# A change to a kernel

A Trainium2 kernel in Tile for eight cores. Each change is traced through the code before it is run; then its result is given, and at the end why.

## The inputs

From the reference program:

~~~python
D_MODEL = 1024
BATCH = 1
SEQ = 512
DEPTH = 2
GRID_W = 64
CTX_LEN = 256
Q_BLOCK = 128
ROPE_BASE = 10000.0
EPS = 1e-6
A_HEADS = 4
A_HD = 64
A_VD = 2 * A_HD
B_HEADS = 8
B_NOPE = 64
B_ROPE = 32
B_QK = B_NOPE + B_ROPE
B_VD = 64
B_QLORA = 384
B_KVLORA = 256
POOL_WINDOWS = (2, 4, 8, 16)
POOL_GROUP = 128
C_WIDTH = len(POOL_WINDOWS) * POOL_GROUP
D_WIDTH = 512
N_BRANCH = 4
BRANCH_W = 512
D_FF = 4 * D_MODEL
IN_SIZES = (2 * A_HEADS * A_HD, 2 * A_HEADS * A_HD, A_HEADS * A_VD,
            B_QLORA, B_KVLORA, B_ROPE,
            C_WIDTH,
            D_WIDTH, D_WIDTH, D_WIDTH,
            N_BRANCH * D_MODEL)
D_IN = sum(IN_SIZES)
kernel_name = 'hybrid_parallel_gated_diffusion_block'
_drawn_inputs = setup_float32
def setup_float32(seed: int = 0) -> dict:
    key = jax.random.key(0)
    ks = jax.random.split(key, 26)
    f32 = jnp.float32
    def nrm(k, shape, scale):
        return jax.random.normal(k, shape, f32) * scale
    def gain(k, shape, noise=0.05):
        return 1.0 + nrm(k, shape, noise)
    return {
        'x': nrm(ks[0], (BATCH, SEQ, D_MODEL), 1.0),
        'c': nrm(ks[1], (BATCH, D_MODEL), 1.0),
        'ctx': nrm(ks[2], (BATCH, CTX_LEN, D_MODEL), 1.0),
        'c_ctx': nrm(ks[3], (D_MODEL,), 1.0),
        'w_mod': nrm(ks[4], (DEPTH, D_MODEL, 6 * D_MODEL), D_MODEL ** -0.5),
        'b_mod': nrm(ks[5], (DEPTH, 6 * D_MODEL), 0.02),
        'g_norm1': gain(ks[6], (DEPTH, D_MODEL)),
        'g_norm2': gain(ks[7], (DEPTH, D_MODEL)),
        'w_in': nrm(ks[8], (DEPTH, D_MODEL, D_IN), D_MODEL ** -0.5),
        'gq_a': gain(ks[9], (DEPTH, A_HD)),
        'gk_a': gain(ks[10], (DEPTH, A_HD)),
        'lam_a': nrm(ks[11], (DEPTH, 4, A_HD), 0.1),
        'g_sub_a': gain(ks[12], (DEPTH, A_VD)),
        'g_cq': gain(ks[13], (DEPTH, B_QLORA)),
        'w_uq': nrm(ks[14], (DEPTH, B_QLORA, B_HEADS * B_QK), B_QLORA ** -0.5),
        'g_ckv': gain(ks[15], (DEPTH, B_KVLORA)),
        'w_ukv': nrm(ks[16], (DEPTH, B_KVLORA, B_HEADS * (B_NOPE + B_VD)), B_KVLORA ** -0.5),
        'gq_b': gain(ks[17], (DEPTH, B_QK)),
        'gk_b': gain(ks[18], (DEPTH, B_QK)),
        'w_pool': nrm(ks[19], (DEPTH, len(POOL_WINDOWS), POOL_GROUP, POOL_GROUP), POOL_GROUP ** -0.5),
        's_pool': gain(ks[20], (DEPTH, C_WIDTH), 0.1),
        'w_conv': nrm(ks[21], (DEPTH, 3, D_WIDTH), 3 ** -0.5),
        'w_branch': nrm(ks[22], (DEPTH, N_BRANCH, BRANCH_W, D_MODEL), BRANCH_W ** -0.5),
        'w_o': nrm(ks[23], (DEPTH, D_MODEL, D_MODEL), D_MODEL ** -0.5),
        'w_ff1': nrm(ks[24], (DEPTH, D_MODEL, D_FF), D_MODEL ** -0.5),
        'w_ff2': nrm(ks[25], (DEPTH, D_FF, D_MODEL), D_FF ** -0.5),
    }
def setup_float32(seed=0):
    import zlib
    import numpy as np
    out = dict(_drawn_inputs(seed))
    spreads = {}
    factors = {'gq_a': 8.0,
     'gk_a': 8.0,
     'lam_a': 3.855,
     'g_sub_a': 4.611,
     'g_cq': 8.0,
     'g_ckv': 8.0,
     'gq_b': 8.0,
     'gk_b': 8.0}
    for name, (base, spread) in spreads.items():
        noise = np.random.default_rng([zlib.crc32(name.encode()), seed]).standard_normal(out[name].shape)
        drawn = base * np.exp(spread * noise) if base else spread * noise
        out[name] = jnp.asarray(drawn.astype(out[name].dtype))
    for name, factor in factors.items():
        out[name] = (out[name] * factor).astype(out[name].dtype)
    return out
def setup_inputs():
    return {k: jnp.asarray(v).astype(jnp.bfloat16) for k, v in setup_float32(0).items()}
~~~

## The kernel

This version passes the check below. Parts that the changes do not touch are left out, as marked.

~~~python
import math
import numpy as np
import concourse.bass as bass
from concourse import mybir
from concourse.kernels.custom_comms import mesh
F32 = mybir.dt.float32
F16 = mybir.dt.float16
BF16 = mybir.dt.bfloat16
ACT = mybir.ActivationFunctionType
ALU = mybir.AluOpType
AX = mybir.AxisListType
G8 = [list(range(8))]
# ... lines 13 to 47 left out
def _bands():
    out = np.zeros((8, 128, 5, 128), np.float32)
    for c in range(8):
        w = 2 << (c // 2)
        h = w // 2
        def block(s_len, t0_src, t0_dst):
            m = np.zeros((128, 128), np.float64)
            for j in range(128):
                t = t0_dst + j
                lo, hi = max(0, t - h), min(s_len, t + h)
                for i in range(128):
                    tt = t0_src + i
# ... lines 60 to 70 left out
def kernel(tc, ins, outs):
    nc = tc.nc
    V, S, P, T = nc.vector, nc.scalar, nc.gpsimd, nc.tensor
# ... lines 74 to 79 left out
    with contextlib.ExitStack() as st:
# ... lines 81 to 83 left out
        tp_ = st.enter_context(tc.sbuf_pool(name="tmp", bufs=2))
        t1_ = st.enter_context(tc.sbuf_pool(name="tmp1", bufs=1))
        sm = st.enter_context(tc.sbuf_pool(name="small", bufs=3))
# ... lines 87 to 95 left out
        def tpt():
            return pt.tile([128, 1024], F16, tag="tp", name="tp")
        def tps():
            return pt.tile([128, 512], F32, tag="tp", name="tps")
        def kp(a):
            return a.rearrange("(k p) n -> p k n", p=128)
        def load_mod(l, W, eng, dep=None):
# ... lines 103 to 122 left out
        def load_qkv(l, W, eng, a, b, step=4):
            src = kp(ins["w_in"][l])
            for k in range(0, 8, step):
                eng.dma_start(out=W["qkv"][:, k:k + step, a:b], in_=src[:, k:k + step, a:b])
        def load_p1_small(l, W):
            gb = ap.tile([96, 960], BF16, tag="gb", name="gb")
            o = 0
            for n, w in (("gk_a", 64), ("gq_a", 64), ("gq_b", 96), ("gk_b", 96), ("g_cq", 384), ("g_ckv", 256)):
                nc.sync.dma_start(out=gb[:, o:o + w], in_=ins[n][l].partition_broadcast(96))
                o += w
            W["gb"] = gb
            lamt = ap.tile([128, 256], BF16, tag="lam", name="lamt")
            nc.sync.dma_start(out=lamt[:], in_=ins["lam_a"][l].rearrange("a b -> (a b)").partition_broadcast(128))
            W["lam"] = lamt
            gs = ap.tile([128, 1], BF16, tag="gs", name="gs")
            nc.sync.dma_start(out=gs[:], in_=ins["g_sub_a"][l].unsqueeze(1))
            W["gs"] = gs
        def load_u(l, W, eng, dep=None):
            wu = ap.tile([128, 4352], BF16, tag="R8", name="wu")
            if dep is not None:
                P.tensor_copy(wu[0:1, 0:1], dep)
            wuq = wu[:, 0:2304].rearrange("p (k n) -> p k n", k=3)
            wukv = wu[:, 2304:4352].rearrange("p (k n) -> p k n", k=2)
            eng.dma_start(out=wuq, in_=kp(ins["w_uq"][l]))
            eng.dma_start(out=wukv, in_=kp(ins["w_ukv"][l]))
            W["uq"], W["ukv"] = wuq, wukv
        def load_p2(l, W, eng, part):
            src = kp(ins["w_in"][l])
# ... lines 151 to 159 left out
        def load_p2_small(l, W):
            wpl = ap.tile([128, 64], BF16, tag="wpool", name="wpool")
            nc.sync.dma_start(out=wpl[:], in_=ins["w_pool"][l, 0])
            W["pool"] = wpl
            spl = ap.tile([64, 1], BF16, tag="spool", name="spool")
            nc.sync.dma_start(out=spl[:], in_=ins["s_pool"][l, bass.ds(pid * 64, 64)].unsqueeze(1), allow_slow_non_contiguous=True)
            W["spool"] = spl
            wcv = ap.tile([128, 3], BF16, tag="wconv", name="wconv")
            nc.sync.dma_start(out=wcv[64:128, :], in_=ins["w_conv"][l].rearrange("a c -> c a"), allow_slow_non_contiguous=True)
            W["conv"] = wcv
        def load_br(l, W, eng):
            wbr = ins["w_branch"][l]
            wbA = ap.tile([128, 4, 128], BF16, tag="wbA", name="wbA")
            eng.dma_start(out=wbA[:], in_=wbr[0].rearrange("(k p) d -> p k d", p=128))
            wbB = ap.tile([128, 4, 128], BF16, tag="wbB", name="wbB")
            eng.dma_start(out=wbB[:], in_=wbr[1].rearrange("(k p) d -> p k d", p=128))
            wbC = ap.tile([128, 8, 128], BF16, tag="wbC", name="wbC")
            eng.dma_start(out=wbC[0:64], in_=wbr[2].rearrange("(k p) d -> p k d", p=64))
            eng.dma_start(out=wbC[64:128], in_=wbr[3].rearrange("(k p) d -> p k d", p=64))
            W["bA"], W["bB"], W["bC"] = wbA, wbB, wbC
# ... lines 180 to 194 left out
        W, Wn = {}, {}
# ... lines 196 to 203 left out
        ident = cp.tile([128, 128], F16, name="ident")
# ... lines 205 to 222 left out
        def rstd_act(out, src, parts, g, scale, mid=None):
# ... lines 224 to 226 left out
        def mods_own(W):
# ... lines 228 to 236 left out
            V.tensor_tensor(msum[:], mown[:], pvv[:, :, :, 1], ALU.add)
            V.tensor_tensor(mown[:], msum[:], W["bmod"][:].unsqueeze(2).to_broadcast([128, 6, 2]), ALU.add)
            return mown
        def mods_gather(l, W, mown):
            mg = ap.tile([128, 8, 12], F32, tag="mg%d" % l, name="mg")
            mesh.tile_mesh_allgather_device(tc, mg[:], mown[:].rearrange("p i b -> p (i b)"), "R p f -> S p R f", replica_groups=G8)
            mv = mg[:].rearrange("p r f -> p (r f)").rearrange("p (a k b) -> p a k b", a=6, b=2)
            AB = ap.tile([128, 2, 8, 2], F32, tag="AB%d" % l, name="AB")
            for z, i in ((0, 1), (1, 4)):
                tmp = sm.tile([128, 8, 2], F32, tag="ab_t", name="ab_t")
                V.tensor_scalar(tmp[:], mv[:, i], 1.0, None, ALU.add)
                V.tensor_tensor(AB[:, z], tmp[:], W["gn"][:, z, :].unsqueeze(2).to_broadcast([128, 8, 2]), ALU.mult)
            return mv, AB
        def layer_gt(mv, z, gt):
            i = (2, 5)[z]
            rep = t1_.tile([128, 8, 96], F16, tag="xn", name="mrep")
            sc = (0.5, 1.0)[z]
            P.tensor_scalar(rep[:, :, 0:64], mv[:, i, :, 0:1].to_broadcast([128, 8, 64]), sc, None, ALU.mult)
            P.tensor_scalar(rep[:, :, 64:96], mv[:, i, :, 1:2].to_broadcast([128, 8, 32]), sc, None, ALU.mult)
            pg = big("C")
            for k in range(8):
                T.matmul(pg[0:96, k * 128:(k + 1) * 128], lhsT=rep[:, k, :], rhs=ident[:], start=True, stop=True)
# ... lines 259 to 269 stand in the diff
        def modulate16(xt, rstd, mv, AB, z, sh, nt, hT, hx=None, after=None):
# ... lines 271 to 290 stand in the diff
                V.tensor_copy(hx[:], hT[:, :, 0:64])
        mown = mods_own(W)
        mods = [None, None]
        mods[0] = mods_gather(0, W, mown)
        def gate_load(dst, dep):
            P.tensor_copy(dst, dep)
        gate_load(W["qkv"][0:1, 4, 1536:1537], mods[0][1][0:1, 0, 0, 0:1])
# ... lines 298 to 301 left out
        load_p1_small(0, W)
        xres = None
        for l in range(2):
            L0 = l == 0
            lam_init = 0.8 - 0.6 * math.exp(-0.3 * l)
            nt = 96 if L0 else 64
            NT = 768 if L0 else 512
            ntile = 6 if L0 else 4
            nhl = 2 if L0 else 1
            mv, AB = mods[l]
            gb = W["gb"]
            ident96 = ident[0:96, 0:96]
            hT = ap.tile([128, 8, 96], F16, tag="hT", name="hT")
            hg = ap.tile([128, 8, 8 * nt], F16, tag="R16", name="hg")
            hLo = hx = None
            if L0:
                rs = row_rstd([x0[:, 0:512], x0[:, 512:1024]], 96)
# ... lines 319 to 323 left out
                ph = big("C")
                pv = ph[:].rearrange("p (k c) -> p k c", k=8)
                for k in range(8):
                    T.matmul(pv[:, k, 0:96], lhsT=x0[:, k * 128:(k + 1) * 128], rhs=dhi[:], start=True, stop=False)
                    T.matmul(pv[:, k, 0:96], lhsT=x0[:, k * 128:(k + 1) * 128], rhs=dlo[:], start=False, stop=True)
                for k0 in (0, 4):
                    ks = slice(k0, k0 + 4)
                    t = tp_.tile([128, 4, 96], F32, tag="h0_t", name="h0_t")
                    for a, b, c in ((0, 64, 0), (64, 96, 1)):
                        n = b - a
                        V.tensor_tensor(t[:, :, a:b], pv[:, ks, a:b], AB[:, 0, ks, c:c + 1].to_broadcast([128, 4, n]), ALU.mult)
                        V.tensor_tensor(t[:, :, a:b], t[:, :, a:b], mv[:, 0, ks, c:c + 1].to_broadcast([128, 4, n]), ALU.add)
                    S.copy(hT[:, ks, :], t[:])
                    (P if k0 == 0 else V).tensor_tensor(hLo[:, ks, :], t[:], hT[:, ks, :], ALU.subtract)
                mesh.tile_mesh_allgather_device(tc, hg[:], hT[:].rearrange("p k c -> p (k c)"), "R p f -> S p R f", replica_groups=G8)
                load_p2(0, W, nc.sync, 0)
                load_qkv(0, W, nc.sync, 1024, 1536, 4)
                load_u(0, W, nc.sync)
                load_p2(0, W, nc.sync, 1)
                load_p2_small(0, W)
                load_br(0, W, nc.sync)
# ... lines 345 to 351 stand in the diff
            hgv = hg[:].rearrange("p r (k c) -> p r k c", k=8)
            C2 = ap.tile([96, 2, 64], F32, tag="C2", name="C2")
            S2 = ap.tile([96, 2, 64], F32, tag="S2", name="S2")
            gb2 = gb[:, 0:128].rearrange("p (z d) -> p z d", z=2)
            P.tensor_tensor(C2[:], rope[:, 0:64].unsqueeze(1).to_broadcast([96, 2, 64]), gb2, ALU.mult)
            P.tensor_tensor(S2[:, :, 0:32], rope[:, 64:96].unsqueeze(1).to_broadcast([96, 2, 32]), gb2[:, :, 32:64], ALU.mult)
            P.tensor_tensor(S2[:, :, 32:64], rope[:, 96:128].unsqueeze(1).to_broadcast([96, 2, 32]), gb2[:, :, 0:32], ALU.mult)
            CB = ap.tile([96, 2, 32], F32, tag="CB", name="CB")
            SB = ap.tile([96, 2, 32], F32, tag="SB", name="SB")
# ... lines 361 to 369 left out
            ls = sm.tile([128, 2], F32, tag="lams", name="lams")
            V.reduce_sum(ls[:], lp[:], AX.X)
            le = sm.tile([128, 2], F32, tag="lame", name="lame")
# ... lines 373 to 380 left out
            def own_proj(ps, a, b, lo):
                n = b - a
                for k in range(8):
                    T.matmul(ps[0:96, 0:n], lhsT=hT[:, k, :], rhs=wq[:, k, a:b], start=(k == 0), stop=(k == 7 and not lo))
                if lo:
                    for k in range(8):
                        T.matmul(ps[0:96, 0:n], lhsT=hLo[:, k, :], rhs=wq[:, k, a:b], start=False, stop=(k == 7))
            def colproj(ps, c0, c1, po=0):
                m = c1 - c0
                for k in range(8):
                    T.matmul(ps[po:po + m, 0:512], lhsT=w2[:, k, c0:c1], rhs=hgv[:, :, k, 0:64], start=(k == 0), stop=(k == 7))
                    if L0:
                        T.matmul(ps[po:po + m, 512:768], lhsT=w2[:, k, c0:c1], rhs=hgv[:, :, k, 64:96], start=(k == 0), stop=(k == 7))
            if L0:
                QA, KA, EA = 0, 96, 480
                QB, KB, EB = 0, 192, 576
            else:
                QA, KA, EA = 0, 32, 128
                QB, KB, EB = 0, 64, 256
            exsA = ap.tile([128, 8, EA], F16, tag="e1a", name="exsA")
            exsB = ap.tile([96, 8, EB], F16, tag="e1b", name="exsB")
            vs = ap.tile([96, 8, 256], F16, tag="vsh2", name="vs")
# ... lines 403 to 408 stand in the diff
            p2 = big("B")
            own_proj(p2[:, 0:512], O_KA, O_KA + 512, L0)
            own_proj(p2[:, 512:1024], O_QA, O_QA + 512, L0)
            sqt = ap.tile([96, 1024], F32, tag="t6", name="sqt")
            ss3 = sm.tile([96, 3], F32, tag="ss3", name="ss3")
            for j, (a, b) in enumerate(((0, 384), (512, 768), (768, 800))):
                S.activation(sqt[:, a:b], p1[0:96, a:b], ACT.Square, scale=(b - a) ** -0.5, accum_out=ss3[:, j:j + 1])
            rs3 = sm.tile([96, 3], F32, tag="rs3", name="rs3")
            rstd_act(rs3[:], ss3[:], 96, 3, 1.0)
            lat16 = ap.tile([96, nhl, 640], F16, tag="mprod", name="lat16")
            if L0:
                latn = ap.tile([96, 640], F32, tag="qBg", name="latn")
                for (a, b, o, j) in ((0, 384, 0, 0), (512, 768, 384, 1)):
                    V.scalar_tensor_tensor(latn[:, o:o + b - a], p1[0:96, a:b], rs3[:, j:j + 1], gb[:, 320 + o:320 + o + b - a], ALU.mult, ALU.mult)
                    S.copy(lat16[:, 0, o:o + b - a], latn[:, o:o + b - a])
# ... lines 424 to 428 left out
            kr = sm.tile([96, 3, 32], F32, tag="kr", name="kr")
# ... lines 430 to 465 left out
            for half in range(2):
                for z in range(nhl):
                    for k in range(3):
                        T.matmul(pq[0:96, half * 512:half * 512 + 384], lhsT=latT[:, z * 5 + k, :], rhs=W["uq"][:, k, half * 384:(half + 1) * 384],
                                 start=(z == 0 and k == 0), stop=(z == nhl - 1 and k == 2))
            u16 = ap.tile([128, NT], F16, tag="yB", name="u16")
            S.copy(u16[:], pu[:, 0:NT])
            S.copy(vsv[:, :, 0, 0:128], pv3)
            P.tensor_copy(vsv[:, :, 1, 0:128], vsv[:, :, 0, 0:128])
            rsb = rsA16[:].unsqueeze(2).to_broadcast([96, 16, 64])
            w1_ = tt1.rearrange("p (g d) -> p g d", d=64)
            w2_ = tt2.rearrange("p (g d) -> p g d", d=64)
            V.tensor_tensor(tt1, tt1, tt2, ALU.add)
            kqA = ap.tile([96, 2048 if L0 else 1024], F16, tag="x1", name="kqA")
            if L0:
                kA = kqA[:, 0:2048].rearrange("p (g z a d) -> p g z a d", g=8, z=2, a=2)
                qA = ap.tile([96, 8, 2, 64], F16, tag="qAx", name="qAx")
                V.tensor_tensor(w2_, w1_, rsb, ALU.mult)
                kv_ = w2_[:, 0:8].unsqueeze(2).to_broadcast([96, 8, 2, 64])
                S.copy(kA[:, :, 0], kv_)
                S.copy(qA[:, :, 0], w2_[:, 8:16])
                V.tensor_tensor(kA[:, :, 1], kv_, kA[:, :, 0], ALU.subtract)
# ... lines 488 to 493 stand in the diff
                for k in range(2):
                    T.matmul(pk[0:96, 0:512], lhsT=latT[:, z * 5 + 3 + k, :], rhs=ukv[:, k, :, 0:64], start=(z == 0 and k == 0), stop=(z == nhl - 1 and k == 1))
            for k in range(2):
                T.matmul(pk[0:96, 512:1024], lhsT=latT[:, 3 + k, :], rhs=ukv[:, k, :, 64:128], start=(k == 0), stop=(k == 1))
            pc_ = big("C")
            colproj(pc_, 128, 256)
            pqv = pq[0:96, :].rearrange("p (z c) -> p z c", z=2)[:, :, 0:384]
            sqq = ap.tile([96, 1280], F32, tag="t6", name="sqq")
            S.activation(sqq[:, 0:768].rearrange("p (z c) -> p z c", z=2), pqv, ACT.Square)
            S.activation(sqq[:, 768:1280], pk[0:96, 0:512], ACT.Square)
            S.copy(vsv[:, :, 0, 128:256], pk[0:96, 512:1024].rearrange("p (h d) -> p h d", d=128))
            P.tensor_copy(vsv[:, :, 1, 128:256], vsv[:, :, 0, 128:256])
            ssB = sm.tile([96, 24], F32, tag="ssB", name="ssB")
# ... lines 507 to 510 left out
            rsB = sm.tile([96, 24], F32, tag="rsB", name="rsB")
            lnB = sm.tile([96, 24], F32, tag="lnB", name="lnB")
            S.activation(lnB[:, 0:16], ssB[:, 0:16], ACT.Ln, scale=1.0 / 64, bias=eps[0:96])
            S.activation(lnB[:, 16:24], ssB[:, 16:24], ACT.Ln, scale=1.0 / 32, bias=eps[0:96])
            S.activation(rsB[:], lnB[:], ACT.Exp, scale=-0.5)
# ... lines 516 to 520 left out
            for half in range(2):
                src = pq[0:96, half * 512:half * 512 + 384].rearrange("p (g d) -> p g d", d=96)
# ... lines 523 to 525 left out
                V.tensor_tensor(r1[:, hs], src[:, :, 64:96], CB[:, 0:1].to_broadcast([96, 4, 32]), ALU.mult)
                V.tensor_tensor(r2[:, hs, 0:16], src[:, :, 80:96], SB[:, 0:1, 0:16].to_broadcast([96, 4, 16]), ALU.mult)
                V.tensor_tensor(r2[:, hs, 16:32], src[:, :, 64:80], SB[:, 0:1, 16:32].to_broadcast([96, 4, 16]), ALU.mult)
            V.tensor_tensor(b2, pk[0:96, 0:512].rearrange("p (g d) -> p g d", d=64), rsB[:, 8:16].unsqueeze(2).to_broadcast([96, 8, 64]), ALU.mult)
            V.tensor_tensor(r1, r1, r2, ALU.add)
            rrb = rsB[:, 16:24].unsqueeze(2).to_broadcast([96, 8, 32])
            gnb = gnp[:].unsqueeze(1).to_broadcast([96, 8, 64])
            if L0:
                V.tensor_tensor(r2, r1, rrb, ALU.mult)
                P.tensor_tensor(b2, b2, gnb, ALU.mult)
                S.copy(qB[:, :, 0, 0:64], b1)
                S.copy(qB[:, :, 0, 64:96], r2)
                V.tensor_tensor(qB[:, :, 1, 0:64], b1, qB[:, :, 0, 0:64], ALU.subtract)
                V.tensor_tensor(qB[:, :, 1, 64:96], r2, qB[:, :, 0, 64:96], ALU.subtract)
                S.copy(kB[:, :, 0, 0:64], b2)
                V.tensor_tensor(kB[:, :, 1, 0:64], b2, kB[:, :, 0, 0:64], ALU.subtract)
            else:
                V.tensor_tensor(qB[:, :, 0, 64:96], r1, rrb, ALU.mult)
                P.tensor_tensor(kB[:, :, 0, 0:64], b2, gnb, ALU.mult)
            pd = tps()
            for t in range(ntile):
# ... lines 547 to 587 stand in the diff
            S.copy(pcs[64:128, 0:NT], pc_[0:64, 0:NT])
            uc = ap.tile([128, 774], F32, tag="uc", name="uc")
            P.memset(uc[64:128, :], 0.0)
            segs = [(0, 512, 1)] + ([(512, 768, 515)] if L0 else [])
            for a, b, o in segs:
                V.tensor_tensor(uc[64:128, o:o + b - a], pcs[64:128, a:b], pc_[64:128, a:b], ALU.mult)
            qb = 48 if L0 else 32
            for hp in range(2):
                tb = tpt()
                for j in range(4 * nhl):
                    T.transpose(tb[0:96, j * 96:(j + 1) * 96], kB[:, hp * 4 + j // nhl, j % nhl, :], ident96)
# ... lines 599 to 606 stand in the diff
                    T.transpose(tb[0:96, j * 96:(j + 1) * 96], qB[:, hp * 4 + j // nhl, j % nhl, :], ident96)
# ... lines 608 to 614 stand in the diff
            exB = ap.tile([96, 8, EB], F16, tag="e2b", name="exB")
            mesh.tile_mesh_alltoall_device(tc, exB[:], exsB[:], "R p S f -> S p R f", replica_groups=G8)
            pbp = big("A")
            colproj(pbp, 256, 320, 64)
            py = big("B")
            for t in range(ntile):
                first = t in (0, 4)
# ... lines 622 to 624 left out
                T.matmul(o, lhsT=d16[:, t, :], rhs=band[:, dia, :], start=True, stop=False)
                if not first:
                    T.matmul(o, lhsT=d16[:, t - 1, :], rhs=band[:, 3, :], start=False, stop=last)
                if not last:
                    T.matmul(o, lhsT=d16[:, t + 1, :], rhs=band[:, 4, :], start=False, stop=True)
            ycp = ap.tile([128, NT], F16, tag="ycp", name="ycp")
            spf = sm.tile([64, 1], F32, tag="spf", name="spf")
            V.tensor_copy(spf[:], W["spool"][:])
            S.activation(ycp[0:64, :], py[0:64, 0:NT], ACT.Copy, scale=spf[:])
            wcf = sm.tile([128, 3], F32, tag="wcf", name="wcf")
            V.tensor_copy(wcf[64:128], W["conv"][64:128])
            cacc = ap.tile([128, 768], F32, tag="mprod", name="cacc")
            cac2 = ap.tile([128, 768], F32, tag="macc", name="cac2")
            for a, b, o in segs:
                n = b - a
                V.tensor_scalar(cacc[64:128, a:b], uc[64:128, o:o + n], wcf[64:128, 1:2], None, ALU.mult)
                V.scalar_tensor_tensor(cac2[64:128, a:b], uc[64:128, o - 1:o - 1 + n], wcf[64:128, 0:1], cacc[64:128, a:b], ALU.mult, ALU.add)
                V.scalar_tensor_tensor(cacc[64:128, a:b], uc[64:128, o + 1:o + 1 + n], wcf[64:128, 2:3], cac2[64:128, a:b], ALU.mult, ALU.add)
            V.tensor_tensor(ycp[64:128, :], cacc[64:128, 0:NT], pbp[64:128, 0:NT], ALU.mult)
            nA = 384 if L0 else 256
            yg = ap.tile([128, 8 * (NT + 2 * nA)], F16, tag="R34", name="yg")
            ygc = yg[:, 0:8 * NT].rearrange("p (r f) -> p r f", r=8)
            ygA = yg[:, 8 * NT:8 * (NT + nA)].rearrange("p (r f) -> p r f", r=8)
            ygB = yg[:, 8 * (NT + nA):8 * (NT + 2 * nA)].rearrange("p (r f) -> p r f", r=8)
            load_f2(l, W, nc.sync)
            th = ap.tile([128, 4, NT], F16, tag="t6", name="th")
            for n, tag in ((2, "C"), (3, "B"), (0, "C"), (1, "C")):
                pg = big(tag)
# ... lines 653 to 659 stand in the diff
            load_f1(l, W, nc.sync)
            load_wo(l, W, nc.sync)
            qBg = ap.tile([96, 2, nhl, nA], F16, tag="qBg", name="qBg")
            qAg = ap.tile([128, nhl, nA], F16, tag="qAg", name="qAg")
            for m in range(nhl):
                cpy = P.tensor_copy if m else V.tensor_copy
                cpy(qAg[:, m, 0:256].rearrange("p (r i) -> p r i", i=32), exA[:, :, QA + m * 48:QA + m * 48 + 32])
                if L0:
                    cpy(qAg[:, m, 256:384].rearrange("p (r i) -> p r i", i=16), exA[:, :, QA + m * 48 + 32:QA + m * 48 + 48])
            for hh in range(2):
                cpy = P.tensor_copy if hh else V.tensor_copy
                for z in range(nhl):
                    o = QB + (hh * nhl + z) * qb
                    cpy(qBg[:, hh, z, 0:256].rearrange("p (r i) -> p r i", i=32), exB[:, :, o:o + 32])
                    if L0:
                        cpy(qBg[:, hh, z, 256:384].rearrange("p (r i) -> p r i", i=16), exB[:, :, o + 32:o + 48])
            macc = ap.tile([128, 768], F32, tag="macc", name="macc")
            ms = ap.tile([128, 8, nt], F16, tag="kBms", name="ms")
            msx = [(0, 512, 0, 64)] + ([(512, 768, 64, 96)] if L0 else [])
            def merge(n, first, last, tag):
                pp = big(tag)
                for a, b, ta, tb_ in msx:
                    if n < 2:
                        ygn, wbn = (ygA, W["bA"]) if n == 0 else (ygB, W["bB"])
                        for h in range(4):
                            if a == 0:
                                rhs = ygn[:, 2 * h:2 * h + 2, 0:256].rearrange("p s (r i) -> p r s i", i=32)
                            else:
                                rhs = ygn[:, 2 * h:2 * h + 2, 256:384].rearrange("p s (r i) -> p r s i", i=16)
                            T.matmul(pp[:, a:b], lhsT=wbn[:, h, :], rhs=rhs, start=(h == 0), stop=(h == 3))
                    else:
                        rows = slice(0, 64) if n == 2 else slice(64, 128)
                        for r in range(8):
                            T.matmul(pp[:, a:b], lhsT=W["bC"][rows, r, :], rhs=ygc[rows, r, a:b], start=(r == 0), stop=(r == 7))
                if first:
                    V.scalar_tensor_tensor(macc[:, 0:NT], th[:, n, :], 1.0, pp[:, 0:NT], ALU.add, ALU.mult)
                    return
                mprod = ap.tile([128, 768], F32, tag="mprod", name="mprod")
                V.scalar_tensor_tensor(mprod[:, 0:NT], th[:, n, :], 1.0, pp[:, 0:NT], ALU.add, ALU.mult)
                if not last:
                    V.tensor_tensor(macc[:, 0:NT], macc[:, 0:NT], mprod[:, 0:NT], ALU.add)
                    return
# ... lines 702 to 709 stand in the diff
                nb = sm.tile([128, 1], F32, tag="nb", name="nb")
                V.tensor_scalar(nb[:], mx[:], -scale, None, ALU.mult)
                sden = sm.tile([128, 1], F32, tag="sden", name="sden")
                S.activation(pout[:, 0:nk], ps[:, 0:nk], ACT.Exp, scale=scale, bias=nb[:], accum_out=sden[:])
                rd = sm.tile([128, 1], F32, tag="rd", name="rd")
                V.reciprocal(rd[:], sden[:])
                return rd
            def diag(rd, second):
                dg = tp_.tile([128, 128], F16, tag="dg%d" % second, name="dg")
                if second:
                    V.tensor_scalar(dg[:], ident[:], rd[:], nlam[:], ALU.mult, ALU.mult)
                else:
                    V.tensor_scalar(dg[:], ident[:], rd[:], None, ALU.mult)
                return dg
            def ptrans(pairs, nkt, dsts):
                step = 3 if nkt == 6 else 2
                for g, t0 in enumerate(range(0, nkt, step)):
                    tpp = tps()
                    for t in range(step):
                        for i, (pe, dg) in enumerate(pairs):
                            T.matmul(tpp[:, t * 128:(t + 1) * 128], lhsT=pe[:, (t0 + t) * 128:(t0 + t + 1) * 128], rhs=dg[:], start=(i == 0), stop=(i == len(pairs) - 1))
                    src = tpp[:, 0:step * 128].rearrange("p (t q) -> p t q", t=step)
# ... lines 732 to 764 left out
            PTB = ap.tile([128, 2, 6, 256], F16, tag="PTB", name="PTB")
# ... lines 766 to 780 left out
                rA = ap.tile([128, 2, 384], F32, tag="uc", name="rA")
# ... lines 782 to 792 left out
            units = [("A", co, a, 0) for co, a in cos] + [("B", co, a, hh) for hh in range(2) for co, a in cos]
            pend = None
            def finish(u):
                (kind, co, a, hh), e = u
                nkt = 2 if co else 6
                last = (co, a) == cos[-1]
                if kind == "A":
# ... lines 800 to 802 left out
                else:
                    ptrans(e, nkt, dB(co, a, hh))
                    if last:
                        if hh == 1:
                            po = big("C")
                            endB(0, po)
                            endB(1, po)
                            S.copy(yB[:], po[:, 0:nA])
                            mesh.tile_mesh_allgather_device(tc, ygB, yB[:], "R p f -> S p R f", replica_groups=G8)
            for u in units:
                kind, co, a, hh = u
# ... lines 814 to 825 stand in the diff
            mesh.tile_mesh_alltoall_device(tc, mr[:], ms[:], "R p S f -> S p R f", replica_groups=G8)
            if L0:
                load_mod(1, Wn, nc.sync, mr[0:1, 0, 0:1])
                load_mod_small(1, Wn)
                new_qkv(Wn)
                load_qkv(1, Wn, nc.sync, 1536, 2208, 4)
            order[0] = "ABC"
            turn[0] = 1
            x1 = ap.tile([96, 1024], F32, tag="x1", name="x1")
            xin = x0 if L0 else xres
            for half in range(2):
                pw = tps()
                cs = slice(half * 512, (half + 1) * 512)
                for k in range(8):
                    T.matmul(pw[0:nt, :], lhsT=mr[:, k, :], rhs=W["o"][:, k, cs], start=(k == 0), stop=(k == 7))
                V.tensor_tensor(x1[0:nt, cs], pw[0:nt, :], gt[0:nt, 0, cs], ALU.mult)
                (V if half else P).tensor_tensor(x1[0:nt, cs], x1[0:nt, cs], xin[0:nt, cs], ALU.add)
            rs = row_rstd([x1[0:nt, 0:512], x1[0:nt, 512:1024]], nt)
            h2 = ap.tile([128, 8, nt], F16, tag="vsh2", name="h2")
            hg2 = ap.tile([128, 2, 8, 4 * nt], F16, tag="R16", name="hg2")
# ... lines 846 to 852 left out
            aT = ap.tile([128, 4, NT], F16, tag="t6", name="aT")
            pfs = {}
            def ff1(m, g):
                if g == 0:
                    pfs[m] = big()
                pf = pfs[m]
                for k in range(4 * g, 4 * g + 4):
                    T.matmul(pf[:, 0:512], lhsT=W["f1"][:, k, m * 128:(m + 1) * 128], rhs=h2v[:, g, :, k % 4, 0:64], start=(k == 0), stop=(k == 7))
                    if L0:
                        T.matmul(pf[:, 512:768], lhsT=W["f1"][:, k, m * 128:(m + 1) * 128], rhs=h2v[:, g, :, k % 4, 64:96], start=(k == 0), stop=(k == 7))
            for m in range(3):
                ff1(m, 0)
            for m in range(4):
# ... lines 866 to 868 left out
                pf = pfs[m]
                ar = tp_.tile([128, 768], F16, tag="pe", name="ar")
                S.activation(ar[:, 0:NT], pf[:, 0:NT], ACT.Relu)
                for a, b, tn in ((0, 512, 4),) + (((512, 768, 2),) if L0 else ()):
                    av = ar[:, a:b].rearrange("p (r t i) -> p t r i", t=tn, i=16)
                    V.tensor_tensor(aT[:, m, a:b].rearrange("p (t r i) -> p t r i", t=tn, i=16), av, av, ALU.mult)
                if L0 and m == 0:
# ... lines 876 to 924 stand in the diff
~~~

## The check

Each version is built for the chip and then run in the instruction-level simulator with its race detector on. The run must end, and the outputs must be finite and agree with the reference within bounds. A version can fail by a data race, a semaphore race, a deadlock, NaN or inf, wrong values, a read of memory that it has not written, or a refusal by the build. The simulator fills memory that was never written with NaN and refuses most reads of bytes that still belong to an earlier tile. Tile gives a tile its slot at its first write; tiles of one tag take their slots in the order in which the code first writes them, while other ready work may be reordered; a deadlock over slots is found when the kernel is built.

## Change 1, to the kernel above

~~~diff
--- before.py
+++ after.py
@@ -259,11 +259,17 @@
             S.copy(gt[:, z, :], pg[0:96, :])
         def row_rstd(xh, nt):
             scr = t1_.tile([96, 1024], F16, tag="xn", name="sqscr")
-            ss = sm.tile([128, 2], F32, tag="ss1", name="ss1")
-            for h in range(2):
-                S.activation(scr[0:nt, h * 512:(h + 1) * 512], xh[h], ACT.Square, scale=1024 ** -0.5, accum_out=ss[0:nt, h:h + 1])
+            ss = sm.tile([128, 3], F32, tag="ss1", name="ss1")
+            o = 0
+            for h, xp in enumerate(xh):
+                w = xp.shape[-1]
+                S.activation(scr[0:nt, o:o + w], xp, ACT.Square, scale=1024 ** -0.5, accum_out=ss[0:nt, h:h + 1])
+                o += w
             sv = sm.tile([128, 1], F32, tag="ssv", name="ssv")
-            V.tensor_tensor(sv[0:nt], ss[0:nt, 0:1], ss[0:nt, 1:2], ALU.add)
+            if len(xh) == 2:
+                V.tensor_tensor(sv[0:nt], ss[0:nt, 0:1], ss[0:nt, 1:2], ALU.add)
+            else:
+                V.tensor_scalar(sv[0:nt], ss[0:nt, 0:1], ss[0:nt, 1:2], ss[0:nt, 2:3], ALU.add, ALU.add)
             rs = sm.tile([128, 1], F32, tag="rsx", name="rsx")
             rstd_act(rs[0:nt], sv[0:nt], nt, 1, 1.0)
             return rs[0:nt]
@@ -271,20 +277,22 @@
             xn = t1_.tile([96, 1024], F16, tag="xn", name="xn")
             V.tensor_scalar(xn[0:nt, 0:512], xt[0:nt, 0:512], rstd, None, ALU.mult)
             S.activation(xn[0:nt, 512:1024], xt[0:nt, 512:1024], ACT.Copy, scale=rstd)
-            tp = tpt()
-            tv = tp[:].rearrange("p (k c) -> p k c", k=8)
+            tva = tpt()[:].rearrange("p (k c) -> p k c", k=8)
+            tvb = tpt()[:].rearrange("p (k c) -> p k c", k=8)
             for k in range(8):
+                tv = tva if k < 6 else tvb
                 T.transpose(tv[:, k, 0:nt], xn[0:nt, k * 128:(k + 1) * 128], ident[0:nt, 0:nt])
             segs = [(0, 64, 0)] + ([(64, 96, 1)] if nt == 96 else [])
-            for g in range(2):
-                k0, kd, k1 = 4 * g, 4 * g + 3, 4 * g + 4
+            for k in (6, 7):
+                for a, b, c in segs:
+                    S.activation(hT[:, k, a:b], tvb[:, k, a:b], ACT.Identity, scale=AB[:, z, k, c:c + 1], bias=mv[:, sh, k, c:c + 1])
+            for g, k0, k1 in ((0, 0, 4), (1, 4, 6)):
                 for a, b, c in segs:
                     n = b - a
-                    t = tp_.tile([128, 3, 64], F32, tag="hm_t", name="hm_t")
-                    V.tensor_tensor(t[:, :, 0:n], tv[:, k0:kd, a:b], AB[:, z, k0:kd, c:c + 1].to_broadcast([128, 3, n]), ALU.mult)
-                    V.tensor_tensor(hT[:, k0:kd, a:b], t[:, :, 0:n], mv[:, sh, k0:kd, c:c + 1].to_broadcast([128, 3, n]), ALU.add)
-                    for k in range(kd, k1):
-                        S.activation(hT[:, k, a:b], tv[:, k, a:b], ACT.Identity, scale=AB[:, z, k, c:c + 1], bias=mv[:, sh, k, c:c + 1])
+                    t = tp_.tile([128, 4, 64], F32, tag="hm_t", name="hm_t")
+                    tw = t[:, 0:k1 - k0, 0:n]
+                    V.tensor_tensor(tw, tva[:, k0:k1, a:b], AB[:, z, k0:k1, c:c + 1].to_broadcast([128, k1 - k0, n]), ALU.mult)
+                    V.tensor_tensor(hT[:, k0:k1, a:b], tw, mv[:, sh, k0:k1, c:c + 1].to_broadcast([128, k1 - k0, n]), ALU.add)
                 if after is not None:
                     after(g)
             if hx is not None:
@@ -345,7 +353,7 @@
                 band = ap.tile([128, 5, 128], F16, tag="band", name="band")
                 nc.sync.dma_start(out=band[:], in_=band_d[bass.ds(pid, 1)].rearrange("a p j t -> (a p) j t"))
             else:
-                rs = row_rstd([xres[:, 0:512], xres[:, 512:1024]], 96)
+                rs = row_rstd([xres[:, 0:512], xres[:, 512:768], xres[:, 768:1024]], 96)
                 hx = ap.tile([128, 8, 64], F16, tag="hLo", name="hx")
                 modulate16(xres, rs, mv, AB, 0, 0, 96, hT, hx)
                 mesh.tile_mesh_allgather_device(tc, hg[:], hx[:].rearrange("p k c -> p (k c)"), "R p f -> S p R f", replica_groups=G8)
@@ -403,6 +411,9 @@
             vsv = vs[:].rearrange("p (h s) f -> p h s f", s=2)
             ptmp = ap.tile([96, 2048], F32, tag="e2b", name="ptmp")
             tt1, tt2 = ptmp[:, 0:1024], ptmp[:, 1024:2048]
+            gt = ap.tile([96, 2, 1024], F16, tag="gt", name="gt")
+            layer_gt(mv, 0, gt)
+            layer_gt(mv, 1, gt)
             p1 = big("A")
             own_proj(p1[:, 0:512], O_CQ, O_CQ + 384, L0)
             own_proj(p1[:, 512:1024], O_CKV, O_CKV + 288, L0)
@@ -488,6 +499,41 @@
                 V.tensor_tensor(qA[:, :, 1], w2_[:, 8:16], qA[:, :, 0], ALU.subtract)
             else:
                 V.tensor_tensor(kqA[:].rearrange("p (g d) -> p g d", d=64), w1_, rsb, ALU.mult)
+            n = 384 if L0 else 96
+            for hp in range(2):
+                tk = tpt()
+                for hh in range(2):
+                    h = hp * 2 + hh
+                    if L0:
+                        for m in range(2):
+                            for z in range(2):
+                                j = hh * 384 + (m * 2 + z) * 96
+                                T.transpose(tk[:, j:j + 96], kA[:, 2 * h + m, z].rearrange("p a d -> p (a d)"), ident96)
+                    else:
+                        T.transpose(tk[:, hh * 96:hh * 96 + 96], kqA[:, h * 128:(h + 1) * 128], ident96)
+                for hh in range(2):
+                    h = hp * 2 + hh
+                    dst, sr = exsA[:, 2 * h:2 * h + 2, KA:KA + n], tk[:, hh * n:(hh + 1) * n].unsqueeze(1).to_broadcast([128, 2, n])
+                    if hp:
+                        V.tensor_copy(dst, sr)
+                    else:
+                        S.copy(dst, sr)
+            tq = tpt()
+            if L0:
+                for g in range(8):
+                    T.transpose(tq[:, g * 96:(g + 1) * 96], qA[:, g].rearrange("p a d -> p (a d)"), ident96)
+                tqv = tq[:, 0:768].rearrange("p (h m c) -> p h m c", h=4, m=2)
+                for m in range(2):
+                    qd = exsA[:, :, QA + 48 * m:QA + 48 * m + 48].rearrange("p (h s) c -> p h s c", s=2)
+                    S.copy(qd[:, :, :, 0:32], tqv[:, :, m, 0:64].rearrange("p h (s c) -> p h s c", s=2))
+                    S.copy(qd[:, :, :, 32:48], tqv[:, :, m, 64:96].rearrange("p h (s c) -> p h s c", s=2))
+            else:
+                for h in range(4):
+                    T.transpose(tq[:, h * 96:(h + 1) * 96], kqA[:, 512 + h * 128:512 + (h + 1) * 128], ident96)
+                tqv = tq[:, 0:384].rearrange("p (h c) -> p h c", h=4)[:, :, 0:64].rearrange("p h (s c) -> p h s c", s=2)
+                V.tensor_copy(exsA[:, :, QA:QA + 32].rearrange("p (h s) c -> p h s c", s=2), tqv)
+            exA = ap.tile([128, 8, EA], F16, tag="e2a", name="exA")
+            mesh.tile_mesh_alltoall_device(tc, exA[:], exsA[:], "R p S f -> S p R f", replica_groups=G8)
             pk = big("B")
             ukv = W["ukv"][:].rearrange("p k (h d) -> p k h d", d=128)
             for z in range(nhl):
@@ -547,41 +593,6 @@
                 T.matmul(pd[:, t * 64:(t + 1) * 64], lhsT=u16[:, t * 128:(t + 1) * 128], rhs=W["pool"][:], start=True, stop=True)
             d16 = ap.tile([128, ntile, 64], F16, tag="d16", name="d16")
             S.copy(d16[:], pd[:, 0:ntile * 64].rearrange("p (t c) -> p t c", c=64))
-            n = 384 if L0 else 96
-            for hp in range(2):
-                tk = tpt()
-                for hh in range(2):
-                    h = hp * 2 + hh
-                    if L0:
-                        for m in range(2):
-                            for z in range(2):
-                                j = hh * 384 + (m * 2 + z) * 96
-                                T.transpose(tk[:, j:j + 96], kA[:, 2 * h + m, z].rearrange("p a d -> p (a d)"), ident96)
-                    else:
-                        T.transpose(tk[:, hh * 96:hh * 96 + 96], kqA[:, h * 128:(h + 1) * 128], ident96)
-                for hh in range(2):
-                    h = hp * 2 + hh
-                    dst, sr = exsA[:, 2 * h:2 * h + 2, KA:KA + n], tk[:, hh * n:(hh + 1) * n].unsqueeze(1).to_broadcast([128, 2, n])
-                    if hh:
-                        V.tensor_copy(dst, sr)
-                    else:
-                        S.copy(dst, sr)
-            tq = tpt()
-            if L0:
-                for g in range(8):
-                    T.transpose(tq[:, g * 96:(g + 1) * 96], qA[:, g].rearrange("p a d -> p (a d)"), ident96)
-                tqv = tq[:, 0:768].rearrange("p (h m c) -> p h m c", h=4, m=2)
-                for m in range(2):
-                    qd = exsA[:, :, QA + 48 * m:QA + 48 * m + 48].rearrange("p (h s) c -> p h s c", s=2)
-                    V.tensor_copy(qd[:, :, :, 0:32], tqv[:, :, m, 0:64].rearrange("p h (s c) -> p h s c", s=2))
-                    S.copy(qd[:, :, :, 32:48], tqv[:, :, m, 64:96].rearrange("p h (s c) -> p h s c", s=2))
-            else:
-                for h in range(4):
-                    T.transpose(tq[:, h * 96:(h + 1) * 96], kqA[:, 512 + h * 128:512 + (h + 1) * 128], ident96)
-                tqv = tq[:, 0:384].rearrange("p (h c) -> p h c", h=4)[:, :, 0:64].rearrange("p h (s c) -> p h s c", s=2)
-                V.tensor_copy(exsA[:, :, QA:QA + 32].rearrange("p (h s) c -> p h s c", s=2), tqv)
-            exA = ap.tile([128, 8, EA], F16, tag="e2a", name="exA")
-            mesh.tile_mesh_alltoall_device(tc, exA[:], exsA[:], "R p S f -> S p R f", replica_groups=G8)
             vd = ap.tile([128, 6, 256], F16, tag="vd", name="vd")
             mesh.tile_mesh_alltoall_device(tc, vd[:], vs[:], "R (t p) S f -> S (R p) t f", sizes={"p": 16, "t": 6}, replica_groups=G8)
             pcs = ap.tile([128, 768], F32, tag="macc", name="pcs")
@@ -599,8 +610,9 @@
                 n = 2 * nhl * 96
                 src = tb[0:96, 0:2 * n].rearrange("p (j c) -> p j c", j=2)
                 dst = exsB[:, hp * 4:hp * 4 + 4, KB:KB + n].rearrange("p (j s) c -> p j s c", s=2)
-                S.copy(dst[:, :, 0], src)
-                V.tensor_copy(dst[:, :, 1], src)
+                cpy = V.tensor_copy if hp else S.copy
+                cpy(dst[:, :, 0], src)
+                cpy(dst[:, :, 1], src)
             for hp in range(2):
                 tb = tpt()
                 for j in range(4 * nhl):
@@ -608,7 +620,7 @@
                 src = tb[0:96, 0:4 * nhl * 96].rearrange("p (j a c) -> p j a c", j=2, a=2 * nhl)
                 dst = exsB[:, hp * 4:hp * 4 + 4, QB:QB + 2 * nhl * qb].rearrange("p (j s) (a c) -> p j s a c", s=2, c=qb)
                 for s_ in range(2):
-                    cpy = V.tensor_copy if s_ else S.copy
+                    cpy = V.tensor_copy if hp else S.copy
                     cpy(dst[:, :, s_, :, 0:32], src[:, :, :, 32 * s_:32 * s_ + 32])
                     if L0:
                         cpy(dst[:, :, s_, :, 32:48], src[:, :, :, 64 + 16 * s_:80 + 16 * s_])
@@ -653,7 +665,6 @@
                 colproj(pg, 320 + 128 * n, 448 + 128 * n)
                 S.activation(th[:, n, :], pg[:, 0:NT], ACT.Tanh, scale=0.5)
             tc.keep_in_program_order(S.preload_act_table_set("natural_log_exp_and_others"))
-            gt = ap.tile([96, 2, 1024], F16, tag="gt", name="gt")
             turn[0] = 0
             order[0] = "AB"
             mesh.tile_mesh_allgather_device(tc, ygc, ycp[:], "R p f -> S p R f", replica_groups=G8)
@@ -702,8 +713,6 @@
                 for a, b, ta, tb_ in msx:
                     w = tb_ - ta
                     V.tensor_tensor(ms[:, :, ta:tb_], macc[:, a:b].rearrange("p (r i) -> p r i", i=w), mprod[:, a:b].rearrange("p (r i) -> p r i", i=w), ALU.add)
-            layer_gt(mv, 0, gt)
-            layer_gt(mv, 1, gt)
             def softmax(ps, nk, scale, pout):
                 mx = sm.tile([128, 1], F32, tag="mx", name="mx")
                 V.reduce_max(mx[:], ps[:, 0:nk], AX.X)
@@ -814,12 +823,10 @@
                 e = [scoreA(co, a, 0), scoreA(co, a, 1)] if kind == "A" else [scoreB(co, a, hh)]
                 if pend is not None:
                     finish(pend)
-                    if pend[0][0] == "A" and u[0] == "B":
-                        merge(2, True, False, "C")
-                    elif kind == "B" and pend[0][3] != hh:
-                        merge(3, False, False, "C")
                 pend = (u, e)
             finish(pend)
+            merge(2, True, False, "C")
+            merge(3, False, False, "C")
             merge(0, False, False, "A")
             merge(1, False, True, "B")
             mr = ap.tile([128, 8, nt], F16, tag="qBmr", name="mr")
@@ -876,49 +883,52 @@
                     gate_load(Wn["qkv"][0:1, 0, 0:1], hg2[0:1, 1, 0, 0:1])
                     load_qkv(1, Wn, nc.sync, 0, 1024, 2)
                     load_qkv(1, Wn, nc.sync, 1024, 1536, 4)
-                    load_p1_small(1, Wn)
-                    load_p2_small(1, Wn)
             if L0:
                 load_p2(1, Wn, nc.sync, 0)
                 load_p2(1, Wn, nc.sync, 1)
             x2 = ap.tile([96, 1024], F32, tag="x2", name="x2")
-            for half in range(2):
-                cs = slice(half * 512, (half + 1) * 512)
-                fp = ap.tile([128, ntile, 512], F16, tag=("e1a", "e1b")[half], name="fpt")
-                fr = ap.tile([nt, 8, 512], F16, tag=("e2a", "e2b")[half], name="frt")
-                for t in range(0, ntile, 2):
+            chunks = [(0, 512, "a"), (512, 768, "b"), (768, 1024, "c")]
+            frs = []
+            for ci, (c0, c1, tg) in enumerate(chunks):
+                w = c1 - c0
+                fp = ap.tile([128, ntile, w], F16, tag=("e1a", "e1b", "qBg")[ci], name="fpt")
+                fr = ap.tile([nt, 8, w], F16, tag=("e2a", "e2b", "PTB")[ci], name="frt")
+                per = 1024 // w
+                for t in range(0, ntile, per):
+                    m = min(per, ntile - t)
                     pf = big()
-                    for tt in range(2):
-                        tq_ = t + tt
+                    for tt in range(m):
                         for k in range(4):
-                            lh = aT[:, k, tq_ * 128:(tq_ + 1) * 128]
-                            T.matmul(pf[:, tt * 512:(tt + 1) * 512], lhsT=lh, rhs=W["f2"][:, k, cs], start=(k == 0), stop=(k == 3))
-                    S.copy(fp[:, t, :], pf[:, 0:512])
-                    V.tensor_copy(fp[:, t + 1, :], pf[:, 512:1024])
+                            T.matmul(pf[:, tt * w:(tt + 1) * w], lhsT=aT[:, k, (t + tt) * 128:(t + tt + 1) * 128], rhs=W["f2"][:, k, c0:c1], start=(k == 0), stop=(k == 3))
+                    h = m // 2
+                    S.copy(fp[:, t:t + h, :], pf[:, 0:h * w].rearrange("p (t f) -> p t f", t=h))
+                    V.tensor_copy(fp[:, t + h:t + m, :], pf[:, h * w:m * w].rearrange("p (t f) -> p t f", t=m - h))
                 mesh.tile_mesh_alltoall_device(tc, fr[:], fp[:], "R (S p) t f -> S (t p) R f", sizes={"p": 16, "t": ntile}, replica_groups=G8)
-                if half == 1 and L0:
-                    load_u(1, Wn, nc.sync, fr[0:1, 0, 0:1])
-                    load_br(1, Wn, nc.sync)
-                if half == 0:
-                    fr0 = fr
-            for half in range(2):
-                cs = slice(half * 512, (half + 1) * 512)
-                frh = (fr0, fr)[half]
+                frs.append(fr)
+                if L0 and ci == 1:
+                    load_p1_small(1, Wn)
+                    load_p2_small(1, Wn)
+            if L0:
+                load_u(1, Wn, nc.sync, frs[2][0:1, 0, 0:1])
+                load_br(1, Wn, nc.sync)
+            for ci, (c0, c1, tg) in enumerate(chunks):
+                cs = slice(c0, c1)
+                w = c1 - c0
                 pz = tps()
                 for r in range(8):
-                    T.matmul(pz[0:nt, :], lhsT=ident[0:nt, 0:nt], rhs=frh[:, r, :], start=(r == 0), stop=(r == 7))
-                V.tensor_tensor(x2[0:nt, cs], pz[0:nt, :], gt[0:nt, 1, cs], ALU.mult)
+                    T.matmul(pz[0:nt, 0:w], lhsT=ident[0:nt, 0:nt], rhs=frs[ci][:, r, :], start=(r == 0), stop=(r == 7))
+                V.tensor_tensor(x2[0:nt, cs], pz[0:nt, 0:w], gt[0:nt, 1, cs], ALU.mult)
                 if L0:
                     V.tensor_tensor(x2[0:nt, cs], x2[0:nt, cs], x1[0:nt, cs], ALU.add)
                 else:
-                    ob = ap.tile([64, 512], BF16, tag=("uc", "macc")[half], name="ob")
+                    ob = ap.tile([64, w], BF16, tag=("uc", "macc", "mprod")[ci], name="ob")
                     V.tensor_tensor(ob[:], x2[0:nt, cs], x1[0:nt, cs], ALU.add)
-                    if half == 0:
-                        ogt = ap.tile([64, 2, 8, 512], BF16, tag="R34", name="ogt")
-                    og = ogt[:, half]
-                    mesh.tile_mesh_allgather_device(tc, og, ob[:], "R p f -> S p R f", replica_groups=G8)
+                    if ci == 0:
+                        ogt = ap.tile([64, 8192], BF16, tag="R34", name="ogt")
+                    ogs = ogt[:, 8 * c0:8 * c1].rearrange("p (r f) -> p r f", r=8)
+                    mesh.tile_mesh_allgather_device(tc, ogs, ob[:], "R p f -> S p R f", replica_groups=G8)
                     ov = outs[0][0].rearrange("(r p) d -> p r d", p=64)
-                    nc.sync.dma_start(out=ov[:, :, cs], in_=og)
+                    nc.sync.dma_start(out=ov[:, :, cs], in_=ogs)
             if L0:
                 xres = x2
                 W = Wn
~~~

### Trace

1. Hunks in order.
   - `row_rstd`: `ss` grows to 3 columns; piece widths come from `xp.shape[-1]`; the three-piece sum is a `tensor_scalar`.
   - `modulate16`: two `tp` tiles; k 0..5 go through `tva`, k 6..7 through `tvb`; `hm_t` becomes [128,4,64].
   - Layer 1 splits `xres` as 512/256/256.
   - `gt` and both `layer_gt` calls move before `p1`, with PSUM tag C and tag `xn`.
   - The `exsA` block and its alltoall move ahead of `pk`, with three `tp` tiles and tag `e2a`.
   - `exsB` copies pick their engine by `hp`.
   - `merge(2)` and `merge(3)` move after the last `finish`.
   - The ff2 tail has three chunks: tags e1a/e1b/qBg for `fp`, e2a/e2b/PTB for `fr`, uc/macc/mprod for `ob`. The small loads move to `ci == 1`.

2. `row_rstd`. For three pieces, o runs 0, 512, 768, so `scr` columns 0:512, 512:768 and 768:1024 are written and `ss` columns 0, 1, 2 each receive one `accum_out`. The sum is `V.tensor_scalar(sv[0:nt], ss[0:nt, 0:1], ss[0:nt, 1:2], ss[0:nt, 2:3], ALU.add, ALU.add)`. Are two pointer scalars legal? The Trainium skill's VectorE page asks that two [P,1] scalars share a dtype; both are F32 and start at partition 0. With two pieces column 2 stays unwritten, and the `len(xh) == 2` branch does not read it. Each scale is 1024 ** -0.5, so the sum is the full mean square.

3. `modulate16`. k = 0..5 are transposed into `tva`, k = 6, 7 into `tvb` at columns 768:1024. ACT reads only `tvb[:, 6]` and `tvb[:, 7]`. Vector reads `tva[:, 0:4]` for g = 0 and `tva[:, 4:6]` for g = 1. No unwritten PSUM column is read. For g = 1, `tw = t[:, 0:2, 0:n]`; only that view is written and read.
   Does `after(g)` see complete halves? At `after(0)`, hT k 0..3 is written. At `after(1)`, k 4, 5 come from Vector and 6, 7 from the ACT loop that the code places first. Whichever half the callback takes, its writers precede it, and `hx` is copied after all eight.
   Each `tp` tile is 1024 × 2 = 2048 B, one bank, so the ACT and Vector streams read separate tiles. How many slots `pt` has is left out. With one slot, `tvb`'s transposes would wait for `tva`'s readers while the code writes `tvb` first-time before those reads; these Vector reads depend on transposes k < 6 alone, and all `tvb` work follows, but ACT's `tvb` reads precede no `tva` read on the same engine. So even that case has no visible cycle.

4. `gt` early. Who still reads the former `gt`? In layer 0, x1 (`gt[0:nt, 0, cs]`) and x2 (`gt[0:nt, 1, cs]`). Layer 1 begins with `row_rstd` over `xres`, which is x2, so the new `gt` write can wait for those reads without a cycle. `mv` is bound at the top of the layer, before `layer_gt`. `mrep` follows `sqscr`/`xn` on tag `xn`, whose readers are all earlier. Tag C holds `ph` in layer 0, fully read before hT is gathered, then the two `pg`. Each `pg` is read by `S.copy(gt[:, z, :], pg[0:96, :])`. The later `pc_ = big("C")` follows in order. All 96 × 1024 columns of both z are written.

5. The `exsA` move. Sources: `kA[:, :, 0]` and `kA[:, :, 1]`, `qA[:, :, 0]` and `qA[:, :, 1]`, or `kqA` in layer 1; all are written in the lines immediately above. Coverage in layer 0: queries 0:48 and 48:96, keys 96:480, equal to EA = 480. In layer 1: 0:32 and 32:128, equal to EA = 128. Heads: hp = 0 fills slots 0..3, hp = 1 fills 4..7. The name `n` is reassigned before `exsB` by `n = 2 * nhl * 96`. Between the two places printed code uses no outer `n`; some lines there are left out. `exA`'s slot in layer 1 was layer 0's first `frt`, read by the ci = 0 `pz`, which feeds x2 and hence layer 1's `hT`. The three `tp` tiles precede `pd` in code and depend on nothing after them.

6. `exsB` copies: both destinations s = 0 and 1 are still written for each hp, only the engine differs. Nothing is dropped.

7. Merges late. The first write of `macc` now comes after the last `finish`. `merge(2, True, ...)` writes `macc` and returns; `merge(3)` takes `mprod` and adds; then 0, then 1 with last. All four branches are summed once. Tag C: `po` is released after `S.copy(yB[:], po[:, 0:nA])`, which precedes merge 2. Does anything in the unit loop need `macc`? The printed lines show none (`rA` uses tag uc). `th`, `ygc` and `W["bC"]` are still live: `aT`, the next t6 tile, comes after `mr`, and `load_br(1)` comes after ff2.

8. ff2 loop, layer 0, ntile 6. ci = 0: w = 512, per = 2, t = 0, 2, 4, m = 2, h = 1. This gives the old copies. ci = 1: w = 256, per = 4; t = 0 has m = 4, h = 2, ACT `pf[:, 0:512]` and Vector `pf[:, 512:1024]`; t = 4 has m = 2, h = 1, ACT 0:256 and Vector 256:512. Layer 1, ntile 4: only t = 0, m = 4. `fp` is full each time.
   Two groups now share a 2 KiB bank (columns 0:256 and 256:512). Does the second `start=True` spoil the first? The PSUM page of the Trainium skill says it clears bits, not data, and the first group has already finished its k = 3 matmul. No loss.
   At t = 4, ACT and Vector read the same bank of one `pf`. Is that a collision? They are accesses to one tile and Tile serialises a same-bank pair of engines within a tensor. Closed.

9. Tags. qBg: `latn` 640 × 4 = 2560 B and `qBg` 2·2·384·2 = 3072 B; the new `fp` is 6·256·2 = 3072 B, no growth. PTB: 2·6·256·2 = 6144 B against 8·256·2 = 4096 B. `ob` in mprod is 512 B against 3072 B. `hm_t` adds 256 B per buffer, 512 B in all; `ss` is 4 B wider. Growth is small and the total cannot be formed.
   Lifetimes: scores and `endB` finish before the merges, so qBg and PTB are free by ff2. Layer 1's PTB follows frs[2]'s `pz` read.

10. Chunk consumers. `pz[0:nt, 0:w]` sums 8 ranks of `frs[ci]`; x2 columns 0:512, 512:768 and 768:1024 are all written. The alltoall output has t·p = 96 or 64 rows, matching nt. `ogs` is `ogt[:, 8*c0:8*c1]`, i.e. 0:4096, 4096:6144, 6144:8192: disjoint, each 8 × w, matching `ov[:, :, cs]`.

11. Loads. `load_p1_small(1)` and `load_p2_small(1)` write gb, lam, gs, wpool, spool, wconv after all layer-0 uses, and before `W = Wn`. `load_u` depends on frs[2], whose alltoall is already issued in code, so the Pool copy waits only on traffic that precedes it. All cores run the collectives in one order.

12. Weighing. No fault followed. The riskiest new access is the shared-bank pair of groups and copies in `pf`, closed by the sequential k loop and by same-tile serialisation. Next is the reuse of qBg and PTB as exchange buffers, closed by equal or smaller bytes and finished readers. The remaining doubt is in left-out lines: `big`, pool sizes and the mesh helper's limits. Forecast: the version passes.

Verdict before the run: it passes the check (chance of passing: 86 in 100).

### Result

The version passed the check.

## Why change 1 passed

A near version was refused by the build:

~~~text
ValueError: Not enough space for pool "tmp" with 17.25 kb per partition, max_allocated=0 in MemoryType.SB. There was 14.25 kb per partition left
Pool allocated at kernel.py:84
~~~

From that version to this one:

~~~diff
--- before.py
+++ after.py
@@ -892,6 +892,6 @@
             for ci, (c0, c1, tg) in enumerate(chunks):
                 w = c1 - c0
-                fp = ap.tile([128, ntile, w], F16, tag=("e1a", "e1b", "e1c")[ci], name="fpt")
-                fr = ap.tile([nt, 8, w], F16, tag=("e2a", "e2c", "e2d")[ci], name="frt")
+                fp = ap.tile([128, ntile, w], F16, tag=("e1a", "e1b", "qBg")[ci], name="fpt")
+                fr = ap.tile([nt, 8, w], F16, tag=("e2a", "e2b", "PTB")[ci], name="frt")
                 per = 1024 // w
                 for t in range(0, ntile, per):
~~~

SBUF space is where it could most easily have broken. The near version's exchange chunks opened three tags that appear nowhere else in the print: `e1c` of 6·256·2 = 3072 B, and `e2c` and `e2d` of 8·256·2 = 4096 B each, together 11264 B (11 KiB) per partition for each buffer of pool `ap`, whose buffer count is not printed. The build then refused pool "tmp", needing 17.25 kb with 14.25 kb left: 3 KiB short. The wider `hm_t` accounts for only 512 B of tmp.

The passing lines, `("e1a", "e1b", "qBg")` and `("e2a", "e2b", "PTB")`, put the chunks in existing slots. The rule is that tiles of one tag share slots sized to the largest of them. `qBg` already holds 2·2·384·2 = 3072 B, `PTB` 2·6·256·2 = 6144 B, and `e2b` `exB`'s 8·576·2 = 9216 B, so none grows. Taking 11 KiB away covers the 3 KiB shortfall; at one buffer per tag it leaves about 8 KiB for pools after tmp.

Sharing is safe in time as well: in code order the attention tiles in `qBg` and `PTB` are last used before the merges, and the second feed-forward product depends on the last merge, which reads the gathered attention output.

On a chip. No chip run of this version is shown, and a pass in the simulator leaves that open.

The trace in hindsight. The forecast was right. Step 9 decided it: the recount gives 3072 B against 3072 B in `qBg`, 4096 B against 6144 B in `PTB`, and 512 B of `hm_t` growth over two buffers. It could not form the space total; the near version's message supplies the margin it lacked. The `pt` slot count in step 3, the units loop in step 7 and the uses of the small weights in step 11 rested on left-out lines. The pass settles for the checker the doubt about `big`, the pool sizes and the mesh helper.

To carry over. When a change splits an exchange buffer into more chunks, check whether each tag named is new or already exists: for each buffer, a new tag adds its full bytes to the pool, while an existing tag adds only what exceeds its largest tile.
